# A change to a kernel

A Trainium2 kernel in raw Bass. Each change is traced through the code before it is run; then its result is given, and at the end why.

## The inputs

From the reference program:

~~~python
D_MODEL = 1024
BATCH = 1
SEQ = 1024
DEPTH = 1
DEC_BATCH = 8
DEC_SEQ = 4
PAST_LEN = 256
PAGE_SIZE = 128
HEAD_DIM = 64
W_FOX = D_MODEL // 4
W_NSA = D_MODEL // 4
W_HG = D_MODEL // 2
H_FOX = W_FOX // HEAD_DIM
H_NSA = W_NSA // HEAD_DIM
DK_HG = 128
DV_HG = 128
H_HG = W_HG // DV_HG
N_NSA_BRANCH_KV = 6
P_IN = 3 * W_FOX + H_FOX + W_NSA + N_NSA_BRANCH_KV * HEAD_DIM + 3 * H_NSA + 2 * H_HG * DK_HG + 2 * W_HG
Q_BLOCK = 128
FOX_FGATE_BIAS = 4.0
CMP_LEN = 32
CMP_STRIDE = 16
CMP_HIDDEN = 128
SLC_LEN = 64
SLC_TOPN = 16
N_LOCAL_FORCED = 2
WINDOW = 512
N_BUCKETS = 32
MAX_DIST = 128
HG_CHUNK = 64
N_EXPERTS = 16
N_GROUPS = 4
E_PER_GROUP = N_EXPERTS // N_GROUPS
TOPK = 2
D_EXPERT = 256
ALPHA = (2 * DEPTH) ** 0.25
BETA = (8 * DEPTH) ** -0.25
EPS = 1e-5
NEG = -1e30
BIG = 1e30
TINY = 1e-30
F32 = jnp.float32
kernel_name = 'hybrid_fox_nsa_hgrn2_grouped_moe_step'
~~~

The reference program's inputs, by name, type and shape:

~~~text
x_prompt: float32 [1, 1024, 1024]
x_sample: float32 [8, 4, 1024]
cache_fox_kv: float32 [1, 20, 128, 2, 4, 64]
cache_fox_logf: float32 [1, 20, 128, 4]
cache_nsa_kv: float32 [1, 20, 128, 4, 64]
state_nsa_win: float32 [1, 8, 256, 2, 64]
state_hgrn: float32 [1, 8, 4, 128, 128]
page_table: int32 [8, 2]
ln_in_g: float32 [1024]
ln_in_b: float32 [1024]
w_in: float32 [1, 1024, 3472]
b_in: float32 [1, 3472]
hg_lb_logits: float32 [1, 512]
hg_norm_g: float32 [1, 128]
nsa_cmp_w1: float32 [1, 2, 32, 64, 128]
nsa_cmp_w2: float32 [1, 2, 128, 64]
nsa_cmp_pe: float32 [1, 2, 32, 64]
rel_bias_table: float32 [32, 4]
w_out: float32 [1, 1024, 1024]
ln1_g: float32 [1, 1024]
ln1_b: float32 [1, 1024]
router_w: float32 [1024, 16]
router_bias: float32 [16]
exp_w1: float32 [1, 16, 1024, 256]
exp_w3: float32 [1, 16, 1024, 256]
exp_w2: float32 [1, 16, 256, 1024]
ln2_g: float32 [1, 1024]
ln2_b: float32 [1, 1024]
~~~

## The kernel

This version passes the check below. Parts that the changes do not touch are left out, as marked.

~~~python
import math
from contextlib import ExitStack
import numpy as np
import concourse.bass as bass
from concourse import mybir
F32 = mybir.dt.float32
I32 = mybir.dt.int32
ALU = mybir.AluOpType
ACT = mybir.ActivationFunctionType
AXX = mybir.AxisListType.X
P = 128
D = 1024
NC = D // P
SEQ = 1024
DB, DS = 8, 4
NS = DB * DS
NTOK = SEQ + NS
NT = 9
# ... lines 19 to 23 left out
HR = 64
HALVES = NE + (2 * NTOK - NE) // HR
SEG = HALVES // 4
TILES = HALVES // 2
SLOTS = HALVES * HR
NLIM = -(-NTOK // HR)
assert HALVES == 4 * SEG
ALPHA = 2 ** 0.25
EPS = 1e-5
# ... lines 33 to 41 left out
SLCW, WINW = 1151, 767
STRIPW = SLCW + WINW
HALF_GELU = NCMP + DB * NCMPS
# ... lines 45 to 50 stand in the diff
    return P if t < 8 else NS
def bucket(n):
    return n if n < 16 else min(31, 16 + int(np.float32(math.log(n / 16)) / math.log(8) * 16 + 1e-6))
CONST = {}
def shape_constants():
    parts, at = [], 0
    def put(name, a):
        nonlocal at
        full = np.zeros((P, a.shape[1]), np.float32)
# ... lines 60 to 71 left out
    q_of, bk = i // 32, i % 32
# ... lines 73 to 94 left out
    put("iota", np.tile(np.arange(P) * 1.0, (P, 1)))
    tokens = np.arange(NT)[None, :] * P + i[:, None]
    put("token_id", np.tile(np.where(tokens < NTOK, tokens, 0), (1, 2)))
# ... lines 98 to 118 left out
        self.nc, self.ctx, self.known = nc, ctx, known
        self.sems, self.count, self.at = {}, {}, {}
# ... lines 121 to 131 left out
class Engine:
    def __init__(self, ev, e, name):
        self.ev, self.e, self.name, self.jobs = ev, e, name, {}
    def stage(self, name):
        self.key = f"{name}_by_{self.name}"
    def at(self, event):
        key, n = self.ev.known[event] if self.ev.known else ("counting", 1)
        return self.ev.sem(key), n
    def own(self):
        return self.ev.sem(self.last), self.ev.count[self.last]
    def done(self, *events):
        self.last = self.key
        return self.ev.add(self.key, 1, events)
    def moved(self, key, event=None):
        return self.ev.add(key, 16, [event or key])
    def free(self, ring):
        n, depth = self.jobs.get(ring, -1) + 1, len(self.banks[ring])
        return self.at(("drained", ring, n - depth) if n >= depth else "ident_in")
    def emptied(self, ring):
        return self.at(("drained", ring, self.jobs[ring]))
    def bank(self, ring):
        n = self.jobs[ring] = self.jobs.get(ring, -1) + 1
        return self.banks[ring][n % len(self.banks[ring])]
    def filled(self, ring, *events):
        return self.done(("filled", ring, self.jobs[ring]), *events)
    def full(self, ring):
        return self.at(("filled", ring, self.jobs.get(ring, -1) + 1))
    def job(self, ring):
        return self.bank(ring)
    def drained(self, ring, *events):
        return self.done(("drained", ring, self.jobs[ring]), *events)
# ... lines 163 to 166 left out
def program(nc, ctx, I, O_, known):
    ev = Events(nc, ctx, known)
    arena = ctx.enter_context(nc.sbuf_tensor("arena", [P, 53200], F32))
    banks = {r: [ctx.enter_context(nc.psum_tensor(f"{r}{n}", [P, 512], F32))[:, :] for n in range(4)] for r in ("vec", "act")}
# ... lines 171 to 174 left out
    class Zone:
        def __init__(self, at):
            self.at = at
        def take(self, n, *shape, dt=F32):
            a = arena[:, self.at:self.at + n]
            self.at += n
            assert self.at <= 53200, self.at
            if dt is not F32:
                a = a.bitcast(dt)
            if len(shape) == 1:
                a = a.rearrange("p (a b) -> p a b", a=shape[0])
            if len(shape) == 2:
                a = a.rearrange("p (a b c) -> p a b c", a=shape[0], b=shape[1])
            return a
    def skew(base, offset, *dims):
        return bass.AP(base.tensor, base.offset + offset, [list(base.ap[0])] + [list(d) for d in dims])
    z = Zone(0)
    consts = z.take(CW)
# ... lines 193 to 199 stand in the diff
    fkv8, nkvg8 = z.take(512), z.take(400)
    GI = z.take(8 * 16, 8)
    pt_sb, tabX = z.take(16, dt=I32), z.take(H)
# ... lines 203 to 205 left out
    z = Zone(top)
# ... lines 207 to 260 left out
    X = z.take(NT * D, NT)
# ... lines 262 to 267 left out
    Ss = [zs.take(SK) for _ in range(4)]
    PTs = [zs.take(3 * (P + 16), 3) for _ in range(4)]
    fox_sums, sparse_sums = zs.take(512), zs.take(P)
    sg, sm, ss, gsel = zs.take(12), zs.take(8), zs.take(8), zs.take(4)
    assert zs.at <= attention_end, (zs.at, attention_end)
    x1T = z.take(NC * NTOK, NC)
# ... lines 274 to 280 stand in the diff
    rs, csum = zr.take(NT * NE, NT), zr.take(10 * NE, 10)
    KK = zk.take(DB * PAST, DB, NP)
    rb, rm, r1, r2, slot = (zr.take(NT * NE, NT) for _ in range(5))
# ... lines 284 to 287 left out
    c12, s12 = zr.take(2 * NT, 2), zr.take(2 * NT, 2)
    s_int, ek_int, change_int = zr.take(2 * NT, 2, dt=I32), zr.take(HALVES, dt=I32), zr.take(HALVES, dt=I32)
    row_of, tile_of, row_token = zr.take(2 * NT), zr.take(2 * NT), zr.take(TILES, dt=I32)
    row_int, tile_int = zr.take(2 * NT, dt=I32), zr.take(2 * NT, dt=I32)
    zi, zx = Zone(z.at), Zone(z.at)
    in_row, in_tile = zi.take(2 * NT * HR, 2 * NT), zi.take(2 * NT * HALVES, 2 * NT)
    rcmp = zi.take(HALVES * NE, HALVES)
# ... lines 295 to 301 stand in the diff
    ysb = [zy.take(D, 2) for _ in range(2)]
    w_blocks = [[(0, HQ + h * P, P), (P, HF + h * P, P), (2 * P, HG + h * P, P), (3 * P, HI + h * P, P)] for h in range(H)]
    w_blocks.append([x for h in range(H) for x in ((h * P, FQ + h * HD, HD), (h * P + HD, NQ + h * HD, HD))])
    w_blocks.append([(0, FK, 512)])
    w_blocks.append([(0, NKV, 396), (396, FF, 4)])
# ... lines 307 to 312 left out
    PAIRS = [(h, i, kinds) for h in range(H) for i in range(8) for kinds in (("fox", "slc"), ("win", "cmp"))]
    def unit_keys(kind, i):
        if kind == "cmp":
            return 0, min(8 * i + 7, NCMP), 1
        first = max(0, i - 4) if kind == "win" else 0
# ... lines 318 to 326 left out
    def bias_pieces(h, i, kind, a, n):
        first, L, _ = unit_keys(kind, i)
# ... lines 329 to 334 left out
        if kind == "win":
            blocks = local_blocks(i)[a > 0]
            return [(0, n, skew(strip_w[h % 2], WIN - P * i + blocks[0] * P, [2 * P, len(blocks)], [1, P]))]
# ... lines 338 to 340 left out
    def score_tiles(d):
        return Sw[d // 2 % 2] if d % 2 else S[d // 2 % 2]
    def turned_tiles(d):
# ... lines 344 to 349 stand in the diff
    x1_rows = nc.dram_tensor("x1_rows", (NTOK, D), F32, kind="Internal").ap()
    y_rows = nc.dram_tensor("y_rows", (SLOTS, D), F32, kind="Internal").ap()
    block = ctx.enter_context(nc.Block())
    def bcast(src, n):
        return bass.AP(src.tensor, src.offset, [[0, P], [1, n]])
    def after(k, n):
        return not isinstance(k, int) or k >= n
# ... lines 357 to 366 left out
    def _(e):
        E = Engine(ev, e, "sync")
        xp, xs = I["x_prompt"][0], I["x_sample"].rearrange("b t d -> (b t) d")
        for t in range(NT):
            e.dma_start(X1[:rows(t), t, :], xp[t * P:(t + 1) * P] if t < 8 else xs).then_inc(*E.moved(f"x{t}_in"))
            if t == 2:
                e.dma_start(ident, I["consts"][:, 0:P]).then_inc(*E.moved("ident_in"))
# ... lines 374 to 379 left out
        def load_w(k):
# ... lines 381 to 383 left out
            for a, c, n in ([w_blocks[0][x] for x in (1, 0, 2, 3)] if k == 0 else w_blocks[k]):
                e.dma_start(dst[:, :, a:a + n], w_view[:, :, c:c + n]).then_inc(*(E.moved(f"w{k % 2}_in", ("w_in", k)) if k else E.moved(f"first{a // P}_in", ("w_in", 0, a // P))))
        load_w(0)
        e.dma_start(consts[:, P:], I["consts"][:, P:]).then_inc(*E.moved("consts_in"))
        e.dma_start(ln_g, bcast(I["ln_in_g"], D)).then_inc(*E.moved("ln_in"))
        e.dma_start(ln_b, bcast(I["ln_in_b"], D)).then_inc(*E.moved("ln_in"))
# ... lines 390 to 399 left out
        e.wait_ge(*E.at("strip rows"))
        e.dma_start(strip_row, strip_tmp[0:H, :]).then_inc(*E.moved("strips_out", "strips stored"))
        load_w(1)
        e.wait_ge(*E.at("x_spill"))
        e.wait_ge(*E.at("strips stored"))
        for h in range(H):
            e.dma_start(strip_rows[h], bcast(strip_row[h], STRIPW)).then_inc(*E.moved("strips_spread", "strips spread"))
# ... lines 407 to 450 left out
        def load_wo(half, chunks):
            cols, name = slice(half * 512, half * 512 + 512), f"wo{half}_in"
            if chunks.start < 4:
                e.dma_start(Wo[half][0:64, chunks, :], wo_rows[0][:, chunks, cols]).then_inc(*E.moved(name))
                e.dma_start(Wo[half][64:128, chunks, :], wo_rows[1][:, chunks, cols]).then_inc(*E.moved(name))
            else:
                e.dma_start(Wo[half][:, chunks, :], wo_rows[2][:, chunks.start - 4:chunks.stop - 4, cols]).then_inc(*E.moved(name))
# ... lines 458 to 461 left out
        e.dma_start(ln_g, bcast(I["ln1_g"][0], D)).then_inc(*E.moved("ln1_in"))
        e.dma_start(ln_b, bcast(I["ln1_b"][0], D)).then_inc(*E.moved("ln1_in"))
# ... lines 464 to 474 left out
        def load_residual(t):
            e.dma_start(X[:rows(t), t, :], x_spill[:rows(t), t * D:(t + 1) * D]).then_inc(*E.moved(f"xres{t}_in"))
        load_residual(0)
        load_residual(1)
        for n in range(DB * NP):
            e.dma_start(skew(FoxK[:, n // NP, n % NP, :], 0, [DB * NP * 256, 2], [1, 256]), kvp[page_of(n)].rearrange("a p k x -> p (a k) x")).then_inc(*E.moved("fox_cache_in"))
# ... lines 481 to 490 left out
        e.wait_ge(*E.at("x1 normalised"))
        e.dma_start(ln_g, bcast(I["ln2_g"][0], D)).then_inc(*E.moved("ln2_in"))
        e.dma_start(ln_b, bcast(I["ln2_b"][0], D)).then_inc(*E.moved("ln2_in"))
        e.wait_ge(*E.at("experts known"))
# ... lines 495 to 502 left out
        e.wait_ge(*E.at("changes known"))
        def next_gate_up(j, p):
            first, second = ((stream, expert_at(stream, j), fresh_at(stream, j)) for stream in (p, 2 + p))
# ... lines 506 to 508 left out
        def next_down(j, p):
            first, second = ((stream, expert_at(stream, j), fresh_at(stream, j)) for stream in (p, 2 + p))
            e.wait_ge(msem["dn_filled"], 4 * j + 2 * p - 2)
            for stream, expert, fresh in (first, second):
# ... lines 513 to 516 left out
        with e.Fori(2, SEG) as j:
            next_gate_up(j, 0)
            next_down(j - 1, 1)
# ... lines 520 to 529 stand in the diff
        E = Engine(ev, e, "tensor")
        E.banks = banks
        mm = e.matmul
        E.stage("p1")
# ... lines 534 to 586 left out
        for n, piece in enumerate(pieces_of(0)):
            if n < 3:
                e.wait_ge(*E.at(("xT ready", n)))
# ... lines 590 to 744 left out
        def scores(d):
            h, i, kinds = PAIRS[d]
            for j, a, n in score_chunks(i, kinds):
                kind = kinds[j]
                first, L, nb = unit_keys(kind, i)
# ... lines 750 to 760 left out
        def transposes(d):
            h, i, kinds = PAIRS[d]
            e.wait_ge(*E.at(("probs", d)))
            for j, kind in enumerate(kinds):
                _, L, nb = unit_keys(kind, i)
# ... lines 766 to 772 left out
        def values(d):
# ... lines 774 to 784 left out
            else:
                bk = E.banks["summed"][0]
                first, L, nb = unit_keys("win", i)
# ... lines 788 to 1027 left out
        bk = E.bank("vec")
        n = NT * NE
        mm(bk[:, 0:n], C["before"], rm.rearrange("p t n -> p (t n)"), start=True, stop=False)
        mm(bk[:, 0:n], ones, csum[:, 0:NT, :].rearrange("p t n -> p (t n)"), start=False, stop=True)
        mm(bk[:, n:n + NE], ones, csum[:, NT, :], start=True, stop=True).then_inc(*E.filled("vec"))
        e.wait_ge(*E.free("vec"))
        bk = E.bank("vec")
        for x in range(2 * NT):
            e.wait_ge(*E.at(("rows placed", x // NT)))
# ... lines 1037 to 1042 stand in the diff
                e.wait_ge(msem["xt_by_act"], k)
                e.wait_ge(msem["xt_by_vec"], k)
            for half in range(2):
                for c in range(4):
                    last = e.transpose(xt_bank[half][:, c * P:(c + 1) * P], xg[buffer][:, 4 * half + c, :], ident)
                last.then_inc(msem["xt_filled"], 1)
        def turn_hidden(k, b):
# ... lines 1050 to 1052 left out
            e.transpose(ht_bank[:, P:2 * P], hid[b][:, P:2 * P], ident).then_inc(msem["ht_filled"], 1)
# ... lines 1054 to 1065 left out
        def down(k, j, p):
# ... lines 1067 to 1069 left out
            for half, done in enumerate(("y_left", "y_right")):
                e.wait_ge(msem[done], k + 1)
                for f in range(2):
                    for g in range(2):
                        o, slot = slice(HR * g, HR * g + HR), (2 * g + p + 1) % 4
                        last = mm(dn_bank[half][o], hT[p][:, f, o], Wd[:, slot, f, half * 512:(half + 1) * 512], start=f == 0, stop=f == 1)
                last.then_inc(msem["dn_filled"], 1)
# ... lines 1077 to 1082 stand in the diff
            gate_up(2 * i + 1, i, 1)
            down(2 * i, i, 0)
            turn_rows(2 * i + 3, 1, 1 if odd else 3)
            turn_hidden(2 * i + 1, 1)
            gate_up(2 * i + 2, i + 1, 0)
            down(2 * i + 1, i, 1)
        two_tiles(0, False)
        with e.Fori(0, SEG // 2 - 1) as i:
            two_tiles(2 * i + 1, True)
            two_tiles(2 * i + 2, False)
        turn_hidden(TILES - 2, 0)
        gate_up(TILES - 1, SEG - 1, 1)
# ... lines 1095 to 1113 stand in the diff
        E.banks = banks
        act = e.activation
        def roots(g):
            r = rstd[:, GROUPS[g][0]:GROUPS[g][-1] + 1]
            e.wait_ge(*E.at(("variances", "ln0", g)))
            act(r, r, ACT.Sqrt).then_inc(*E.done(("rstd", "ln0", g)))
        def turned(g, rings=("vec", "act")):
            a, n = GROUPS[g][0] * P, sum(rows(t) for t in GROUPS[g])
            for c in range(NC):
                ring = "act" if c % 2 else "vec"
                if ring in rings:
                    e.wait_ge(*E.full(ring))
                    bk = E.job(ring)
                    act(xT[:, c, a:a + n], bk[:, 0:n], ACT.Identity, bias=lncol[:, 1, c:c + 1], scale=lncol[:, 0, c:c + 1]).then_inc(*E.drained(ring, ("xT ready", g)))
# ... lines 1128 to 1134 left out
        e.wait_ge(*E.at(("eps", 0)))
        act(rstd[:, 0:1], eps_col, ACT.Sqrt).then_inc(*E.done("root table"))
        for a in range(0, STRIPW, 512):
# ... lines 1138 to 1140 left out
            act(strip_tmp[0:H, a:a + n], bk[0:H, 0:n], ACT.Identity, scale=-1.0).then_inc(*E.drained("act", "strip rows"))
# ... lines 1142 to 1150 left out
        def projected(k, m, third):
# ... lines 1152 to 1154 left out
            if k < H:
                dst = (HQs, HZ, HY)[m][k % 2]
                act(dst[:, a:a + n], bk[:, 0:n], ACT.Identity, bias=bcol[:, 4 * m + k:4 * m + k + 1]).then_inc(*E.drained("act", ("projected", k, m)))
# ... lines 1158 to 1163 left out
            last.then_inc(*E.drained("act", "QT ready"))
        def softplus(h):
# ... lines 1166 to 1168 left out
            act(ke, ke, ACT.Exp, scale=-1.0).then_inc(*E.done())
            e.wait_ge(*E.own())
            act(ke, ke, ACT.Ln, bias=1.0).then_inc(*E.done(("softplus", h)))
# ... lines 1172 to 1246 left out
        act(LF, LF, ACT.Exp, scale=-1.0).then_inc(*E.done())
        e.wait_ge(*E.own())
        act(LF, LF, ACT.Ln, bias=1.0).then_inc(*E.done("fox softplus"))
# ... lines 1250 to 1266 left out
        def sums(d):
            h, i, _ = PAIRS[d]
# ... lines 1269 to 1271 left out
        for it in range(n + 3):
# ... lines 1273 to 1278 left out
            if 0 <= d < n:
                h, i, kinds = PAIRS[d]
                for j, kind in enumerate(kinds):
                    _, L, nb = unit_keys(kind, i)
# ... lines 1283 to 1292 left out
            if it < n:
                h, i, kinds = PAIRS[it]
                for j, kind in enumerate(kinds):
                    _, L, _ = unit_keys(kind, i)
# ... lines 1297 to 1300 left out
        def rstd_of(tag, t):
            r = rstd[:rows(t), t:t + 1]
            e.wait_ge(*E.at(("variance", tag, t)))
            act(r, r, ACT.Ln).then_inc(*E.done())
            e.wait_ge(*E.own())
            act(r, r, ACT.Exp, scale=-0.5).then_inc(*E.done(("rstd", tag, t)))
# ... lines 1307 to 1316 left out
        def sample_exps():
            for k in range(4):
                e.wait_ge(*E.at(("sample scores", k)))
                x = Ss[k][:, 0:(SK if k < 3 else NCMPS)]
                act(x, x, ACT.Exp, bias=sm[:, k:k + 1], accum_out=ss[:, k:k + 1]).then_inc(*E.done(("sample exp", k)))
        def sample_probs_turned():
            for k in range(4):
                e.wait_ge(*E.full("act"))
                bk = E.job("act")
                if k < 3:
                    e.copy(PTs[k][:, 0:2, 0:P], bk[:, 0:2 * P].rearrange("p (c n) -> p c n", c=2)).then_inc(*E.done())
                    e.copy(PTs[k][:NS, 2, 0:P], bk[:NS, 2 * P:3 * P]).then_inc(*E.drained("act"))
# ... lines 1329 to 1375 left out
        def gate_exp(k, b):
# ... lines 1377 to 1379 left out
            act(eb[b], gu_bank[b][:, 0:FE], ACT.Exp, scale=-1.0).then_inc(msem["exp_done"], 1)
        def hidden_turned(k, b):
            e.wait_ge(msem["ht_filled"], k + 1)
            e.copy(hT[b], ht_bank[:, 0:2 * P].rearrange("p (c n) -> p c n", c=2)).then_inc(msem["ht_done"], 1)
        e.wait_ge(*E.at("row tokens"))
# ... lines 1385 to 1404 stand in the diff
        E.banks = banks
        tt, ts, stt, cp = e.tensor_tensor, e.tensor_scalar, e.scalar_tensor_tensor, e.tensor_copy
        def transposed(dst, tag, tiles=range(NT)):
            for t in tiles:
                r = rows(t)
                e.wait_ge(*E.full("vec"))
                bk = E.job("vec")
# ... lines 1412 to 1417 stand in the diff
                r = rows(t)
                e.wait_ge(*E.at(f"x{t}_in"))
                for half in range(2):
                    e.bn_stats(stats[:r, t, 6 * half:6 * half + 6], X1[:r, t, 512 * half:512 * half + 512]).then_inc(*E.done())
            e.wait_ge(*E.own())
            for t in tiles:
                r = rows(t)
                e.bn_aggr(mv[:r, t, :], stats[:r, t, :]).then_inc(*E.done())
# ... lines 1426 to 1429 left out
            ts(r, mv[:, tiles[0]:tiles[-1] + 1, 1], EPS, None, ALU.add).then_inc(*E.done(("variances", "ln0", g)))
            e.wait_ge(*E.at(("rstd", "ln0", g)))
            e.reciprocal(r, r).then_inc(*E.done())
            e.wait_ge(*E.own())
            for t in tiles:
                x, r = X1[:rows(t), t, :], rows(t)
                ts(x, x, mv[:r, t, 0:1], rstd[:r, t:t + 1], ALU.subtract, ALU.mult).then_inc(*E.done(("x normal", t)))
        e.wait_ge(*E.at("ln_in"))
        def gain_and_shift(g):
            e.wait_ge(*E.at(("x transposed pe", g)))
            for t in GROUPS[g]:
                x, r = X1[:rows(t), t, :], rows(t)
                tt(x, x, ln_g[:r], ALU.mult).then_inc(*E.done())
                e.wait_ge(*E.own())
                tt(x, x, ln_b[:r], ALU.add).then_inc(*E.done(("x scaled", t)))
# ... lines 1445 to 1449 left out
        for c in range(0, NC, 2):
            e.wait_ge(*E.full("vec"))
            bk = E.job("vec")
            ts(xT[:, c, a:a + n], bk[:, 0:n], lncol[:, 0, c:c + 1], lncol[:, 1, c:c + 1], ALU.mult, ALU.add).then_inc(*E.drained("vec", "xT by vec"))
# ... lines 1454 to 1460 left out
        e.memset(skew(reset, 0, [P, 8]), 0.0).then_inc(*E.done())
        e.memset(skew(reset, SEQ, [DS, DB]), 0.0).then_inc(*E.done())
        e.wait_ge(*E.at("attn_in"))
        ts(bcolq[:, 1, :], bcolq[:, 0, :], -HD ** -0.5, None, ALU.mult).then_inc(*E.done())
        e.wait_ge(*E.own())
        ts(bcolq[:, 0, :], bcolq[:, 0, :], HD ** -0.5, None, ALU.mult).then_inc(*E.done("bcolq ready"))
# ... lines 1467 to 1469 left out
        for h in range(H):
# ... lines 1471 to 1475 left out
            stt(lev[0], hz, 0.0, ke, ALU.min, ALU.subtract).then_inc(*E.done())
            e.wait_ge(*E.own())
            tt(hk, lev[0], hz, ALU.subtract).then_inc(*E.done(("g-z", h)))
# ... lines 1479 to 1710 left out
        def add_halves(d):
            h, i, _ = PAIRS[d]
# ... lines 1713 to 1721 left out
        for it in range(n + 3):
# ... lines 1723 to 1775 left out
        def sample_scores():
            e.wait_ge(*E.own())
            for k in range(4):
                w = SK if k < 3 else NCMPS
                bias = f_bias if k == 0 else s_bias[:, 0:SK] if k < 3 else s_bias[:, SK:SKC]
# ... lines 1781 to 1843 left out
        def step(ins, *ev_):
            ins.then_inc(*E.done(*ev_))
            e.wait_ge(*E.own())
# ... lines 1847 to 1853 left out
        def route(tiles):
# ... lines 1855 to 1871 left out
            limit = gm_.rearrange("p t g -> p (t g)").unsqueeze(2).to_broadcast([P, 4 * n, 4])
# ... lines 1873 to 1923 left out
        bk = E.job("vec")
# ... lines 1925 to 1937 left out
        tt(slot, bk[:, 0:NT * NE].rearrange("p (t n) -> p t n", n=NE), cnt.unsqueeze(1).to_broadcast(b3), ALU.add).then_inc(*E.drained("vec"))
# ... lines 1939 to 1943 left out
        i18 = s_int.rearrange("p n t -> p (n t)")
        step(cp(i18, s18))
        for dst, whole, op, by in ((tile_of, tile_int, ALU.logical_shift_right, 6), (row_of, row_int, ALU.bitwise_and, HR - 1)):
            step(ts(whole, i18, by, None, op))
            step(cp(dst, whole))
        for n in range(2):
            x = slice(n * NT, (n + 1) * NT)
            for dst, width, at in ((in_tile, HALVES, tile_of), (in_row, HR, row_of)):
                w = [P, NT, width]
                step(tt(dst[:, x], C["iota"][:, 0:width].unsqueeze(1).to_broadcast(w), at[:, x].unsqueeze(2).to_broadcast(w), ALU.is_equal))
                if dst is in_tile:
                    step(tt(dst[:, x], dst[:, x], C["token_id"][:, x].unsqueeze(2).to_broadcast(w), ALU.mult))
            E.ev.at[("rows placed", n)] = (E.key, E.ev.count[E.key])
        step(tt(change[:, 1:], ek[:, 1:], ek[:, 0:HALVES - 1], ALU.not_equal))
        step(cp(change_int[:, 1:], change[:, 1:]), "changes known")
        e.wait_ge(*E.full("vec"))
        bk = E.job("vec")
# ... lines 1961 to 1966 stand in the diff
        step(tt(rt1, c12[:, 0, :], c12[:, 1, :], ALU.add))
        step(ts(rt1, rt1, TINY, None, ALU.max))
        step(e.reciprocal(rt1, rt1))
        step(stt(c12, c12, 1 / ALPHA, rt1.unsqueeze(1).to_broadcast([P, 2, NT]), ALU.mult, ALU.mult), "weights known")
        def rows_turned(k, b):
# ... lines 1972 to 1974 left out
            cp(xgT[b][:, 4:8, :], xt_bank[1].rearrange("p (c n) -> p c n", c=4)).then_inc(msem["xt_by_vec"], 1)
        def silu(k, b):
            g, u = gu_bank[b][:, 0:FE], gu_bank[b][:, FE:]
            e.wait_ge(msem["exp_done"], k + 1)
            ts(eb[b], eb[b], 1.0, None, ALU.add).then_inc(msem["silu_steps"], 1)
            e.wait_ge(msem["silu_steps"], 3 * k + 1)
            e.reciprocal(eb[b], eb[b]).then_inc(msem["silu_steps"], 1)
            e.wait_ge(msem["silu_steps"], 3 * k + 2)
            tt(eb[b], eb[b], g, ALU.mult).then_inc(msem["silu_steps"], 1)
            e.wait_ge(msem["silu_steps"], 3 * k + 3)
            tt(hid[b], eb[b], u, ALU.mult).then_inc(msem["hidden_done"], 1)
# ... lines 1986 to 2036 stand in the diff
        tt = e.tensor_tensor
        e.dma_start(tab33[0:32, :], I["rel_bias_table"]).then_inc(*E.moved("tab_in"))
        e.dma_start(tab33[32:33, :], I["masked_row"]).then_inc(*E.moved("tab_in"))
        e.dma_start(onehot[0:33, :], I["bucket_rows"]).then_inc(*E.moved("tab_in"))
        for t in range(NT):
            e.wait_ge(*E.at(("x scaled", t)))
            e.dma_start(x_spill[:rows(t), t * D:(t + 1) * D], X1[:rows(t), t, :]).then_inc(*E.moved("x_spill"))
        E.stage("hgrn")
        for h in range(H):
# ... lines 2046 to 2057 left out
            e.dma_start(O_["new_hgrn_p"][0, 0, h], Sall[:, 8, :]).then_inc(*E.moved("hgrn_out", ("states stored", h)))
            e.wait_ge(*E.at(("new states", h)))
            e.dma_start(O_["new_hgrn_s"][0, :, h].rearrange("b d v -> d b v"), VM).then_inc(*E.moved("hgrn_out", ("states stored", h)))
        E.stage("p2b")
        for b in range(DB):
            e.dma_start(O_["new_nsa_win_s"][0, b, 0:PAST - DS].rearrange("t k d -> t (k d)"), I["state_nsa_win"][0, b, DS:].rearrange("t k d -> t (k d)")).then_inc(*E.moved("kv_out"))
        e.wait_ge(*E.at("fkv ready"))
        e.wait_ge(*E.at("nkvg ready"))
        e.wait_ge(*E.at("LF ready"))
        e.dma_start(O_["new_fox_kv_p"][0, 0].rearrange("(t p) k h d -> p t (k h d)", p=P), fkv).then_inc(*E.moved("kv_out"))
        e.dma_start(O_["new_nsa_kv_p"][0, 0].rearrange("(t p) k d -> p t (k d)", p=P), nkvg[:, :, 0:256]).then_inc(*E.moved("kv_out"))
        e.dma_start(O_["new_nsa_win_p"][0, 0].rearrange("(t p) k d -> p t (k d)", p=P), nkvg[:, 4:8, 256:384]).then_inc(*E.moved("kv_out"))
        e.dma_start(O_["new_fox_logf_p"][0, 0].rearrange("(t p) h -> p t h", p=P), LF[:, 0:8, :]).then_inc(*E.moved("kv_out"))
        e.dma_start(O_["new_fox_kv_s"][0].rearrange("b t k h d -> (b t) (k h d)"), fkv8[:NS]).then_inc(*E.moved("kv_out"))
        e.dma_start(O_["new_nsa_kv_s"][0].rearrange("b t k d -> (b t) (k d)"), nkvg8[:NS, 0:256]).then_inc(*E.moved("kv_out"))
        e.dma_start(O_["new_fox_logf_s"][0].rearrange("b t h -> (b t) h"), LF[:NS, 8, :]).then_inc(*E.moved("kv_out"))
        for b in range(DB):
            e.dma_start(O_["new_nsa_win_s"][0, b, PAST - DS:].rearrange("t k d -> t (k d)"), nkvg8[DS * b:DS * b + DS, 256:384]).then_inc(*E.moved("kv_out"))
        E.stage("attn")
        for d, (h, i, kinds) in enumerate(PAIRS):
            if d % 16 == 0:
                if h == 0:
                    e.wait_ge(*E.at(("cumf", h)))
                    tt(foxdiag[h % 2], cumf[h % 2].rearrange("p (t k) -> p t k", t=8), C["diagmask"].unsqueeze(1).to_broadcast([P, 8, P]), ALU.add).then_inc(*E.done(("foxdiag", h)))
            if d % 16 == 9 and h + 1 < H:
                e.wait_ge(*E.at(("cumf", h + 1)))
                tt(foxdiag[(h + 1) % 2], cumf[(h + 1) % 2].rearrange("p (t k) -> p t k", t=8), C["diagmask"].unsqueeze(1).to_broadcast([P, 8, P]), ALU.add).then_inc(*E.done(("foxdiag", h + 1)))
# ... lines 2085 to 2087 left out
        e.wait_ge(*E.at(("states stored", H - 1)))
        for x in (QS, QSall, QN, LFn, *(p[:, :, P:] for p in PTs)):
            e.memset(x, 0.0).then_inc(*E.done("sample zeros"))
        E.stage("moe")
        for t in range(NT):
            e.wait_ge(*E.at(("x1", t)))
            e.dma_start(x1_rows[t * P:t * P + rows(t)], X[:rows(t), t, :]).then_inc(*E.moved("x1_stored", "x1 stored"))
        def fetch(k):
            e.indirect_dma_start(xg[k % 4].rearrange("p c n -> p (c n)"), None, x1_rows,
                                 bass.IndirectOffsetOnAxis(ap=row_token[:, k % 2 * SEG + k // 2:k % 2 * SEG + k // 2 + 1], axis=0)).then_inc(msem[f"x{k % 2}_loaded"], 16)
# ... lines 2098 to 2106 stand in the diff
        fetch(1)
        for k in range(TILES):
# ... lines 2109 to 2130 stand in the diff
           ("new_hgrn_p", (1, 1, H, P, P)), ("new_fox_kv_s", (1, DB, DS, 2, H, HD)), ("new_fox_logf_s", (1, DB, DS, H)),
           ("new_nsa_kv_s", (1, DB, DS, 4, HD)), ("new_nsa_win_s", (1, DB, PAST, 2, HD)), ("new_hgrn_s", (1, DB, H, P, P))]
def kernel(**inputs):
# ... lines 2134 to 2138 left out
    known = None
    for _ in range(2):
        nc = bacc.Bacc("TRN2", target_bir_lowering=False, num_devices=1)
        t_in = {n: nc.dram_tensor(f"in_{n}", a.shape, mybir.dt.from_np(a.dtype), kind="ExternalInput").ap() for n, a in arrays.items()}
        t_out = {n: nc.dram_tensor(f"out_{n}", s, F32, kind="ExternalOutput").ap() for n, s in OUTPUTS}
        known = build(nc, t_in, t_out, known)
    r = run_bass_kernel_spmd(nc, [{f"in_{n}": a for n, a in arrays.items()}], core_ids=[0])
    return tuple(r.results[0][f"out_{n}"] for n, _ in OUTPUTS)
~~~

## The check

Each version is built for the chip and then run in the instruction-level simulator with its race detector on. The run must end, and the outputs must be finite and agree with the reference within bounds. A version can fail by a data race, a semaphore race, a deadlock, NaN or inf, wrong values, a read of memory that it has not written, or a refusal by the build. The simulator fills memory that was never written with NaN and refuses most reads of bytes that still belong to an earlier tile.

## Change 1, to the kernel above

~~~diff
--- before.py
+++ after.py
@@ -45,6 +45,7 @@
 GELU = 2 * HALF_GELU
 WINDOWS = NTOK // 16 + 16 * DB - 1
 ROUTED = (range(0, 4), range(4, 6), range(6, 9))
+FIRST = 17
 SK = PAST + NS
 SKC = SK + NCMPS
 def rows(t):
@@ -193,7 +194,7 @@
     C = {n: consts[:, a:a + w] for n, (a, w) in CONST.items()}
     ident, ones = C["ident"], C["ones"]
     ln_g, ln_b = z.take(D), z.take(D)
-    eps_col = z.take(1)
+    eps_col, eps_out = z.take(1), z.take(1)
     stats, mv, rstd = z.take(NT * 12, NT), z.take(NT * 2, NT), z.take(NT)
     LF, GT, tmp9 = z.take(NT * 4, NT), z.take(NT * 12, NT), z.take(NT * 16, NT)
     QTs = z.take(H * NS, H)
@@ -274,7 +275,7 @@
     Wgu = Zone(z.at - 4096).take(4 * NC * 512, 4, NC)
     z.take(3 * NC * 512)
     Wd = Zone(body - 4 * NTOK).take(4 * 2 * D, 4, 2)
-    gathered = Zone(z.at - 12288).take(8 * D, 8)
+    pair = [[X[:, 4 + 2 * (n % 2) + m, :] if n < 7 else X[:, 2 * (n - 7) + m, :] for m in range(2)] for n in range(NT)]
     rbias, rw = zr.take(NE), zr.take(NC * 32, NC)
     zk = Zone(53200 - DB * PAST)
     assert zr.at <= zk.at
@@ -295,7 +296,14 @@
     hid, hT = [zx.take(FE) for _ in range(2)], [zx.take(2 * P, 2) for _ in range(2)]
     eb = [zx.take(FE) for _ in range(2)]
     xg = [X[:, n, :].rearrange("p (c n) -> p c n", c=NC) for n in range(4)]
-    weigh = zx.take(2 * NT * P, 2, NT)
+    in_turn, before_it, upto = (zx.take(TILES * 8, TILES) for _ in range(3))
+    in_place, ordered = zx.take(8 * P, 8), zx.take(8 * 40, 8, 5)
+    marks = ordered.rearrange("p t v n -> p (t v n)")[:, 0:TILES * 8]
+    turn_slot = zx.take(2 * NT)
+    turn, over_turn, totals, starts = zx.take(2 * NT), zx.take(2 * NT), zx.take(TILES), zx.take(TILES)
+    last_turn, place, place_tile, place_row = (zx.take(8) for _ in range(4))
+    place_int, tile8_int, row8_int = (zx.take(8, dt=I32) for _ in range(3))
+    order_int, order_c = zx.take(24, 3, dt=I32), zx.take(16, 2)
     assert zx.at <= attention_end + NC * D + 824
     zy = Zone(body + 4 * NTOK + NT * D)
     xgT = [zy.take(D, NC) for _ in range(2)]
@@ -344,6 +352,7 @@
         return PTw if d % 2 else PT
     xt_bank, ht_bank = (banks["act"][0], banks["vec"][0]), banks["act"][1]
     gu_bank, dn_bank = (banks["vec"][1], banks["vec"][2]), (banks["act"][2], banks["vec"][3])
+    order_bank = banks["act"][3]
     msem = {n: ctx.enter_context(nc.semaphore(f"moe_{n}")) for n in
             ("x0_loaded", "x1_loaded", "gu0_loaded", "gu1_loaded", "gu2_loaded", "gu3_loaded", "d0_loaded", "d1_loaded", "d2_loaded", "d3_loaded", "xt_filled", "xt_by_act", "xt_by_vec", "gu_filled", "exp_done",
              "silu_steps", "hidden_done", "ht_filled", "ht_done", "dn_filled", "y_left", "y_right", "y0_stored", "y1_stored")}
@@ -520,10 +529,10 @@
             next_gate_up(j, 1)
             next_down(j, 0)
         next_down(SEG - 1, 1)
-        yp, ys = O_["y_prompt"][0], O_["y_sample"].rearrange("b t d -> (b t) d")
-        for t in range(NT):
-            e.wait_ge(*E.at(("y normalised", t)))
-            e.dma_start(yp[t * P:(t + 1) * P] if t < 8 else ys, X[:rows(t), t, :]).then_inc(*E.moved("y_out"))
+        e.wait_ge(*E.at(("y normalised", 8)))
+        e.dma_start(O_["y_sample"].rearrange("b t d -> (b t) d"), pair[8][1][:NS]).then_inc(*E.moved("y_out"))
+        for n in range(5, 8):
+            e.wait_ge(*E.at(("rows out", n)))
         e.wait_ge(*E.at("y_out"))
     @block.tensor
     def _(e):
@@ -1037,6 +1046,12 @@
             for g in range(2):
                 last = mm(bk[HR * g:HR * g + HR, 0:TILES], in_row[:, x, :], in_tile[:, x, TILES * g:TILES * (g + 1)], start=x == 0, stop=x == 2 * NT - 1)
         last.then_inc(*E.filled("vec"))
+        e.wait_ge(*E.emptied("act"))
+        e.wait_ge(*E.at("turns counted"))
+        n = TILES * 8
+        mm(order_bank[:, 0:n], C["before"], in_turn.rearrange("p k t -> p (k t)"), start=True, stop=False)
+        mm(order_bank[:, 0:n], ones, before_it.rearrange("p k t -> p (k t)"), start=False, stop=True)
+        mm(order_bank[:, n:n + TILES], ones, upto[:, :, 7], start=True, stop=True).then_inc(*E.done("turns summed"))
         def turn_rows(k, b, buffer):
             e.wait_ge(msem[f"x{b}_loaded"], 8 * k - 8 * b + 16)
             if after(k, 1):
@@ -1077,6 +1092,10 @@
         turn_rows(0, 0, 0)
         turn_rows(1, 1, 1)
         gate_up(0, 0, 0)
+        e.wait_ge(*E.at("places known"))
+        for t in range(8):
+            last = mm(order_bank[:, 256:296], in_place[:, t, :], ordered[:, t].rearrange("p v n -> p (v n)"), start=t == 0, stop=t == 7)
+        last.then_inc(*E.done("order known"))
         def two_tiles(i, odd):
             turn_rows(2 * i + 2, 0, 0 if odd else 2)
             turn_hidden(2 * i, 0)
@@ -1095,19 +1114,6 @@
         down(TILES - 2, SEG - 1, 0)
         turn_hidden(TILES - 1, 1)
         down(TILES - 1, SEG - 1, 1)
-        E.stage("combine")
-        e.wait_ge(*E.at("weights spread"))
-        e.wait_ge(msem["y_right"], TILES + 1)
-        for t in range(NT):
-            r = rows(t)
-            e.wait_ge(*E.at(("gathered", t)))
-            for half in range(2):
-                o = slice(half * 512, half * 512 + 512)
-                e.wait_ge(*E.free("vec"))
-                bk = E.bank("vec")
-                for n in range(2):
-                    last = mm(bk[:r], weigh[:r, n, t, 0:r], gathered[:r, 2 * (t % 4) + n, o], start=n == 0, stop=n == 1)
-                last.then_inc(*E.filled("vec", ("combined", t)))
     @block.scalar
     def _(e):
         E = Engine(ev, e, "scalar")
@@ -1385,20 +1391,33 @@
         rows_turned(0, 0)
         rows_turned(1, 1)
         gate_exp(0, 0)
+        def deviation(n):
+            r = P if n < 8 else NS
+            e.wait_ge(*E.at(("variance", "ln2", n)))
+            act(rstd[:r, n:n + 1], mv[:r, n, 1:2], ACT.Sqrt, bias=eps_out[:r]).then_inc(*E.done(("deviation", n)))
         def two_tiles(i):
             for b in range(2):
                 k = 2 * i + 1 + b
                 rows_turned(k + 1, b)
                 hidden_turned(k - 1, b)
+                if isinstance(k, int) and k >= FIRST + 2:
+                    deviation(k - FIRST - 2)
                 gate_exp(k, 1 - b)
         two_tiles(0)
-        with e.Fori(1, TILES // 2 - 1) as i:
+        with e.Fori(1, FIRST // 2 + 1) as i:
+            two_tiles(i)
+        for i in range(FIRST // 2 + 1, TILES // 2 - 1):
             two_tiles(i)
         hidden_turned(TILES - 2, 0)
+        deviation(TILES - FIRST - 3)
         gate_exp(TILES - 1, 1)
         hidden_turned(TILES - 1, 1)
-        for t in range(NT):
-            rstd_of("ln2", t)
+        for n in range(TILES - FIRST - 2, NT):
+            if n >= 6:
+                r, scale = (P, order_c[:, 0, n:n + 1]) if n < 8 else (NS, c12[:NS, 0, n:n + 1])
+                e.wait_ge(*E.at(("gathered", n)))
+                act(pair[n][0][:r], pair[n][0][:r], ACT.Copy, scale=scale).then_inc(*E.done(("first weighed", n)))
+            deviation(n)
     @block.vector
     def _(e):
         E = Engine(ev, e, "vector")
@@ -1412,6 +1431,7 @@
                 cp(dst[:, 0:4, t * P:t * P + r], bk.rearrange("p (c n) -> p c n", c=4)[:, :, 0:r]).then_inc(*E.drained("vec", tag))
         E.stage("ln0")
         e.memset(eps_col, EPS).then_inc(*E.done(("eps", 0)))
+        e.memset(eps_out, EPS / ALPHA ** 2).then_inc(*E.done(("eps", 1)))
         e.memset(mv, 1.0).then_inc(*E.done())
         for g, tiles in enumerate(GROUPS):
             for t in tiles:
@@ -1961,6 +1981,24 @@
         cp(row_token, bk[:, 0:TILES]).then_inc(*E.drained("vec", "row tokens"))
         for n in ("hidden_done", "ht_done", "y_left", "y_right"):
             e.sem_inc(msem[n], 1)
+        step(ts(over_turn, tile_of, float(SEG), 1.0 - 2 * SEG, ALU.is_ge, ALU.mult))
+        step(stt(turn, tile_of, 2.0, over_turn, ALU.mult, ALU.add))
+        for limit, less in ((2 * SEG, 2 * SEG + 1), (3 * SEG, 2 * SEG - 1)):
+            step(ts(over_turn, tile_of, float(limit), -float(less), ALU.is_ge, ALU.mult))
+            step(tt(turn, turn, over_turn, ALU.add))
+        step(tt(last_turn, turn[:, 0:8], turn[:, NT:NT + 8], ALU.max))
+        e.memset(marks, 1.0).then_inc(*E.done())
+        e.wait_ge(*E.own())
+        e.memset(skew(marks, 0, [8, TILES]), 0.0).then_inc(*E.done())
+        step(ts(over_turn, tile_of, 2.0 * SEG, float(HR), ALU.is_ge, ALU.mult))
+        step(stt(over_turn, turn, float(P), over_turn, ALU.mult, ALU.add))
+        step(tt(turn_slot, over_turn, row_of, ALU.add))
+        step(cp(i18, turn_slot))
+        slots = turn_slot.rearrange("p (n t) -> p n t", n=2)
+        w = [P, TILES, 8]
+        step(tt(in_turn, C["iota"][:, 0:TILES].unsqueeze(2).to_broadcast(w), last_turn.unsqueeze(1).to_broadcast(w), ALU.is_equal))
+        step(e.tensor_tensor_scan(upto.rearrange("p k t -> p (k t)"), marks, in_turn.rearrange("p k t -> p (k t)"), 0.0, ALU.mult, ALU.add))
+        step(tt(before_it, upto, in_turn, ALU.subtract), "turns counted")
         for n, r in enumerate((r1, r2)):
             step(tt(rb, r, rs, ALU.mult))
             step(e.tensor_reduce(c12[:, n, :], rb, AXX, ALU.add))
@@ -1986,51 +2024,78 @@
         def output(k, b, buffer):
             rows_ = xg[buffer].rearrange("p c n -> p (c n)")
             if after(k, 2):
-                e.wait_ge(msem[f"y{b}_stored"], 16 * k - 16 * b)
+                e.wait_ge(msem[f"y{b}_stored"], 8 * k - 8 * b)
             for half, done in enumerate(("y_left", "y_right")):
                 e.wait_ge(msem["dn_filled"], 2 * k + 1 + half)
                 stt(ysb[b][:, half, :], rows_[:, half * 512:half * 512 + 512], ALPHA, dn_bank[half], ALU.mult, ALU.add).then_inc(msem[done], 1)
+        def places():
+            w = [P, TILES, 8]
+            e.wait_ge(*E.at("turns summed"))
+            step(cp(totals, order_bank[:, TILES * 8:TILES * 9]))
+            step(e.tensor_tensor_scan(starts, ones[:, 0:TILES], totals, 0.0, ALU.mult, ALU.add))
+            step(tt(starts, starts, totals, ALU.subtract))
+            step(tt(before_it, order_bank[:, 0:TILES * 8].rearrange("p (k t) -> p k t", t=8), starts.unsqueeze(2).to_broadcast(w), ALU.add))
+            step(tt(before_it, before_it, in_turn, ALU.mult))
+            step(e.tensor_reduce(place, before_it.rearrange("p k t -> p t k"), AXX, ALU.add))
+            step(cp(place_int, place))
+            step(ts(tile8_int, place_int, 7, None, ALU.logical_shift_right))
+            step(ts(row8_int, place_int, P - 1, None, ALU.bitwise_and))
+            step(cp(place_tile, tile8_int))
+            step(cp(place_row, row8_int))
+            w = [P, 8, P]
+            step(tt(in_place, C["iota"].unsqueeze(1).to_broadcast(w), place_row.unsqueeze(2).to_broadcast(w), ALU.is_equal))
+            w = [P, 8, 8]
+            for v, column in enumerate((C["token_id"], slots[:, 0], slots[:, 1], c12[:, 0], c12[:, 1])):
+                step(tt(ordered[:, :, v, :], C["iota"][:, 0:8].unsqueeze(1).to_broadcast(w), place_tile.unsqueeze(2).to_broadcast(w), ALU.is_equal))
+                step(tt(ordered[:, :, v, :], ordered[:, :, v, :], column[:, 0:8].unsqueeze(2).to_broadcast(w), ALU.mult))
+            E.ev.at["places known"] = (E.key, E.ev.count[E.key])
+        def finish(n):
+            r = P if n < 8 else NS
+            a, b = (x[:r] for x in pair[n])
+            c = order_c[:, :, n:n + 1] if n < 8 else c12[:NS, :, n:n + 1]
+            e.wait_ge(*E.at(("gathered", n)))
+            if n < 6:
+                step(ts(a, a, c[:, 0], None, ALU.mult))
+            else:
+                e.wait_ge(*E.at(("first weighed", n)))
+            step(stt(b, b, c[:, 1], a, ALU.mult, ALU.add))
+            for half in range(2):
+                e.bn_stats(stats[:r, n, 6 * half:6 * half + 6], b[:, 512 * half:512 * half + 512]).then_inc(*E.done())
+            e.wait_ge(*E.own())
+            step(e.bn_aggr(mv[:r, n, :], stats[:r, n, :]), ("variance", "ln2", n))
+            if n == 0:
+                e.wait_ge(*E.at("ln2_in"))
+            step(stt(b, b, mv[:r, n, 0:1], ln_g[:r], ALU.subtract, ALU.mult))
+            e.wait_ge(*E.at(("deviation", n)))
+            step(e.reciprocal(rstd[:r, n:n + 1], rstd[:r, n:n + 1]))
+            step(stt(b, b, rstd[:r, n:n + 1], ln_b[:r], ALU.mult, ALU.add), ("y normalised", n))
         rows_turned(0, 0)
         rows_turned(1, 1)
+        places()
         silu(0, 0)
+        e.wait_ge(*E.at("order known"))
+        step(cp(order_int, order_bank[:, 256:280].rearrange("p (v n) -> p v n", v=3)))
+        step(cp(order_c, order_bank[:, 280:296].rearrange("p (v n) -> p v n", v=2)), "order ready")
         def two_tiles(i, odd):
             for b in range(2):
                 k = 2 * i + 1 + b
                 rows_turned(k + 1, b)
+                if isinstance(k, int) and k >= FIRST + 2:
+                    finish(k - FIRST - 2)
                 silu(k, 1 - b)
                 output(k - 1, b, 2 * odd + b)
         two_tiles(0, False)
-        with e.Fori(0, TILES // 4 - 1) as i:
+        with e.Fori(0, FIRST // 4) as i:
             two_tiles(2 * i + 1, True)
             two_tiles(2 * i + 2, False)
+        for i in range(FIRST // 2 + 1, TILES // 2 - 1):
+            two_tiles(i, i % 2 == 1)
+        finish(TILES - FIRST - 3)
         silu(TILES - 1, 1)
         output(TILES - 2, 0, 2)
         output(TILES - 1, 1, 3)
-        E.stage("combine")
-        def last_step(t):
-            x, r = X[:rows(t), t, :], rows(t)
-            e.wait_ge(*E.at(("rstd", "ln2", t)))
-            stt(x, x, rstd[:r, t:t + 1], ln_b[:r], ALU.mult, ALU.add).then_inc(*E.done(("y normalised", t)))
-        e.wait_ge(*E.at("ln2_in"))
-        for t in range(NT):
-            r, sums = rows(t), []
-            for half in range(2):
-                e.wait_ge(*E.full("vec"))
-                sums.append(E.job("vec"))
-                e.bn_stats(stats[:r, t, 6 * half:6 * half + 6], sums[half][:r]).then_inc(*E.done())
-            e.wait_ge(*E.own())
-            e.bn_aggr(mv[:r, t, :], stats[:r, t, :]).then_inc(*E.done())
-            e.wait_ge(*E.own())
-            ts(rstd[:r, t:t + 1], mv[:r, t, 1:2], EPS / ALPHA ** 2, None, ALU.add).then_inc(*E.done(("variance", "ln2", t)))
-            E.jobs["vec"] -= 1
-            for half in range(2):
-                o = slice(half * 512, half * 512 + 512)
-                stt(X[:r, t, o], sums[half][:r], mv[:r, t, 0:1], ln_g[:r, o], ALU.subtract, ALU.mult).then_inc(*E.drained("vec"))
-                E.jobs["vec"] += 1 - half
-            e.wait_ge(*E.own())
-            if t:
-                last_step(t - 1)
-        last_step(NT - 1)
+        for n in range(TILES - FIRST - 2, NT):
+            finish(n)
     @block.gpsimd
     def _(e):
         E = Engine(ev, e, "gpsimd")
@@ -2098,9 +2163,17 @@
         def store(k):
             e.wait_ge(msem["y_left"], k + 2)
             e.wait_ge(msem["y_right"], k + 2)
-            for g in range(2):
-                at = HR * ((2 * g + k % 2) * SEG + k // 2)
-                e.dma_start(y_rows[at:at + HR].rearrange("p (c n) -> p c n", c=2), ysb[k % 2][HR * g:HR * g + HR]).then_inc(msem[f"y{k % 2}_stored"], 16)
+            e.dma_start(y_rows[k * P:(k + 1) * P].rearrange("p (c n) -> p c n", c=2), ysb[k % 2]).then_inc(msem[f"y{k % 2}_stored"], 16)
+        def stored(k):
+            for m in (k - 1, k):
+                e.wait_ge(msem[f"y{m % 2}_stored"], 16 * (m // 2 + 1))
+        def gather(n, r, slots):
+            done = min(FIRST + n, TILES) * P
+            for m in range(2):
+                e.indirect_dma_start(pair[n][m][:r], None, y_rows[0:done], bass.IndirectOffsetOnAxis(ap=slots[:r, m, n:n + 1], axis=0)).then_inc(*E.moved(f"gather{n % 3}", ("gathered", n)))
+        def scatter(n):
+            e.wait_ge(*E.at(("y normalised", n)))
+            e.indirect_dma_start(O_["y_prompt"][0], bass.IndirectOffsetOnAxis(ap=order_int[:, 0, n:n + 1], axis=0), pair[n][1], None).then_inc(*E.moved(f"scatter{n % 3}", ("rows out", n)))
         e.wait_ge(*E.at("row tokens"))
         e.wait_ge(*E.at("x1 stored"))
         fetch(0)
@@ -2109,22 +2182,27 @@
             if k + 2 < TILES:
                 e.wait_ge(msem["xt_filled"], 2 * k + 2)
                 fetch(k + 2)
+            if k >= FIRST + 3:
+                scatter(k - FIRST - 3)
+            if k == FIRST + 1:
+                e.wait_ge(*E.at("order ready"))
+            if k >= FIRST + 1:
+                stored(k - 2)
+                if k >= FIRST + 3:
+                    e.wait_ge(*E.at(("rows out", k - FIRST - 3)))
+                gather(k - FIRST - 1, P, order_int[:, 1:3])
             if k:
                 store(k - 1)
-            if k == 3:
-                e.wait_ge(*E.at("weights known"))
-            if 3 <= k < 3 + NT:
-                for n in range(2):
-                    e.tensor_scalar(weigh[:, n, k - 3, :], ident, c12[:, n, k - 3:k - 2], None, ALU.mult).then_inc(*E.done("weights spread"))
+        scatter(TILES - FIRST - 3)
         store(TILES - 1)
-        for b in range(2):
-            e.wait_ge(msem[f"y{b}_stored"], 32 * (TILES // 2))
-        for t in range(NT):
-            if t >= 4:
-                e.wait_ge(*E.at(("combined", t - 4)))
-            for n in range(2):
-                e.indirect_dma_start(gathered[:rows(t), 2 * (t % 4) + n, :], None, y_rows,
-                                     bass.IndirectOffsetOnAxis(ap=s_int[:rows(t), n, t:t + 1], axis=0)).then_inc(*E.moved(f"gather{t % 4}", ("gathered", t)))
+        e.wait_ge(*E.at(("rows out", TILES - FIRST - 3)))
+        stored(TILES - 2)
+        gather(TILES - FIRST - 1, P, order_int[:, 1:3])
+        stored(TILES - 1)
+        gather(TILES - FIRST, P, order_int[:, 1:3])
+        gather(NT - 1, NS, s_int)
+        for n in range(TILES - FIRST - 2, NT - 1):
+            scatter(n)
     return dict(ev.at)
 OUTPUTS = [("y_prompt", (1, SEQ, D)), ("y_sample", (DB, DS, D)), ("new_fox_kv_p", (1, 1, SEQ, 2, H, HD)),
            ("new_fox_logf_p", (1, 1, SEQ, H)), ("new_nsa_kv_p", (1, 1, SEQ, 4, HD)), ("new_nsa_win_p", (1, 1, WIN, 2, HD)),
~~~

### Trace

1. The diff in order.
- FIRST = 17 is new. `eps_out` is one more float in the low zone.
- `gathered` is dropped. `pair` maps n<7 to X rows 4..7, n=7 to X 0,1 and n=8 to X 2,3.
- `weigh` is dropped for `in_turn`, `before_it`, `upto`, `in_place`, `ordered` and small tiles. `order_bank` = act[3].
- Sync stores only the sample rows and waits for "rows out" 5..7.
- PE gets two ordering matmul groups and loses its combine stage.
- ScalarE gets `deviation` and weighs the first row for n>=6.
- VectorE gets the turn arithmetic, `places`, `finish` and a partly unrolled loop. The `y{b}_stored` wait is halved.
- GpSimd stores one whole tile per k, gathers from k=18, and scatters `y_prompt` rows. Semaphores are `gather{n%3}` and `scatter{n%3}`.

2. Constants. HALVES = 16+2096//64 = 48, SEG = 12, TILES = 24, SLOTS = 3072. Tile k holds halves (2g+k%2)*12+k//2. The turn of half h must be 2h, 2h-23, 2h-48 or 2h-71 for the four streams. The code adds -23 at h>=12, -25 at >=24 and -23 at >=36, giving exactly these. The slot is turn*128 + 64*(h>=24) + row, which matches `y_rows[k*P:(k+1)*P]` with `ysb` row 64g+r.

3. Space. zx: hid/hT/eb end at 1536, `in_turn` 1728, `before_it` 1920, `upto` 2112, `in_place` 3136, `ordered` 3456, small tiles to 3654. The old end was 1536+2304 = 3840, so that assert holds. The shift by `eps_out` is one word; its slack in other zones cannot be formed from printed lines.

4. Do the new zx tiles overwrite live zi tiles? `in_tile` spans 1152..2016 and PE reads it. VectorE writes `in_turn` only after `cp(row_token, ...)`, which follows the full wait on the last matmul reading it. `rcmp` is used up before that too. Closed.

5. Ordering arithmetic. `marks` is 1 except at every eighth position, so the scan counts over t inside each k. `before` @ `in_turn` counts earlier partitions of the same t; `ones` @ `before_it` counts all tokens of smaller t. Adding `starts` gives a permutation of 0..1023. The third matmul's start in columns 192..215 clears bits, not the finished data in 0..191. The later group uses 256..295, 40 columns = 5*8. `order_int` reads 24 and `order_c` reads 16. `places` reads the bank before "places known", and PE writes after it.

6. Is `order_bank` free? PE waits for `emptied("act")`; the fixed banks are act 0,1,2 and vec 0,1,2,3, so act[3] has no other user.

7. Does gather(n) find all its rows stored? At most (24-T)*128 tokens have last turn >= T. With T=17+n, at least 1024-(7-n)*128 = (n+1)*128 tokens finish earlier. This covers batch n exactly, whatever the routing. Indices stay below `done`.

8. Store waits. k=18: `stored(16)` asks y1>=128 (tiles 1..15) and y0>=144 (0..16), all issued. gather(0) reads tiles 0..16, and store(17) lies outside. k=20: tiles up to 18 for done=19. Tail: `stored(22)` for done=23, `stored(23)` for 24. `output` waits 8k-8b: 16 at k=2, one store of 16 per tile. Exact.

9. Buffer reuse. k=20: scatter(0), wait "rows out" 0, gather(2) into X 4,5. k=23: scatter(3), gather(5) into X 6,7. Tail: scatter(4), wait for its rows, gather(6) into X 4,5. X 0..3 are refilled after `store(23)` waited y_left and y_right >= 25, so outputs 20..23 have read them.

10. Loop coverage. VectorE Fori(0,4) covers pairs 1..8, then 9 and 10. ScalarE Fori(1,9), then 9 and 10. finish and deviation 0..3 run at k=19..22, 4 before tile 23, 5..8 after. finish(0) at k=19 needs gather(0) at GpSimd trip 18, which needs output(16), done in VectorE trip 17. No cycle. `deviation(n)` waits for the variance, which `finish` emits before waiting for it. The tail is acyclic too.

11. `finish` has an own wait between dependent VectorE operations. Its [P,1] scalars have landed before use. `deviation` is sqrt(var + EPS/ALPHA²), then reciprocal. `ln2_in` is waited at n=0. For n>=6 ScalarE weighs row 0 and "first weighed" guards it.

12. Do two gathers in flight share a semaphore? gather0: 0,3,6; gather1: 1,4,7; gather2: 2,5,8. gather(3) follows scatter(0), whose "y normalised" 0 implies gather(0) landed. gather(6) follows scatter(3), and gather(7) follows scatter(4). gather(8) needs gather(5) waited. After gather(5) at k=23 the queue runs `store(22)`, `scatter(4)`, `store(23)`, the wait for "rows out" 4, `stored(22)`, gather(6), `stored(23)`, gather(7), `gather(NT - 1, NS, s_int)`. None of these waits needs `finish(5)` or "gathered" 5. VectorE reaches `output(TILES - 1, 1, 3)` before `finish(5)`, so y_right >= 25 says nothing about it either.

13. Values: gather2 gets 32 from n=2, 64 from n=5, 96 from n=8. `finish(5)` waits gather2 >= 64. With gather(5) and gather(8) both outstanding, completions of gather(8) can fill the 64. The Trainium skill's DMA page names this hazard for two DMAs sharing one semaphore and asks for one per slot in flight. Does the finished store(23) order them? That page has each engine's increment land after earlier writes of that engine, so on silicon the data of gather(5) is probably down. No semaphore says so, however, and issue order is not completion order. The increments have no wait between them.

14. Scatter semaphores: 5, 6, 7 reuse those of 2, 3, 4, all waited by GpSimd. Scatters 5..7 overlap in time on `y_prompt` but name distinct rows. A detector taking the whole access pattern could object; with actual rows it is clean.

15. Weighing. Arithmetic, slots, buffers and progress close. The fault left is `gather{n%3}` for n=5 and n=8, which lacks the wait every other reuse has. It is a semaphore race by structure, though in time gather(5) likely finishes first. The overlapping scatters rank behind it. The forecast is a semaphore race on gather2, with real doubt over whether queue order through store(23) is accepted.

Verdict before the run: it fails with a semaphore race (chance of passing: 50 in 100).

### Result

The version passed the check. It also gave the right result on a Trainium2 chip.

## Why change 1 passed

A near version failed with a semaphore race:

~~~text
SemaphoreRace: Activation (I-8267) waits for semaphore $203 gather0 >= 128, which can be met by Pool (I-11840) (incremented it to 112), Pool (I-11843) (incremented it to 128) and also by Pool (I-11854) (incremented it to 144), Pool (I-11857) (incremented it to 160): on hardware the wait may pass after either.
~~~

From that version to this one:

~~~diff
--- before.py
+++ after.py
@@ -532,5 +532,5 @@
         e.wait_ge(*E.at(("y normalised", 8)))
         e.dma_start(O_["y_sample"].rearrange("b t d -> (b t) d"), pair[8][1][:NS]).then_inc(*E.moved("y_out"))
-        for n in range(6, 8):
+        for n in range(5, 8):
             e.wait_ge(*E.at(("rows out", n)))
         e.wait_ge(*E.at("y_out"))
@@ -2171,8 +2171,8 @@
             done = min(FIRST + n, TILES) * P
             for m in range(2):
-                e.indirect_dma_start(pair[n][m][:r], None, y_rows[0:done], bass.IndirectOffsetOnAxis(ap=slots[:r, m, n:n + 1], axis=0)).then_inc(*E.moved(f"gather{n % 2}", ("gathered", n)))
+                e.indirect_dma_start(pair[n][m][:r], None, y_rows[0:done], bass.IndirectOffsetOnAxis(ap=slots[:r, m, n:n + 1], axis=0)).then_inc(*E.moved(f"gather{n % 3}", ("gathered", n)))
         def scatter(n):
             e.wait_ge(*E.at(("y normalised", n)))
-            e.indirect_dma_start(O_["y_prompt"][0], bass.IndirectOffsetOnAxis(ap=order_int[:, 0, n:n + 1], axis=0), pair[n][1], None).then_inc(*E.moved(f"scatter{n % 2}", ("rows out", n)))
+            e.indirect_dma_start(O_["y_prompt"][0], bass.IndirectOffsetOnAxis(ap=order_int[:, 0, n:n + 1], axis=0), pair[n][1], None).then_inc(*E.moved(f"scatter{n % 3}", ("rows out", n)))
         e.wait_ge(*E.at("row tokens"))
         e.wait_ge(*E.at("x1 stored"))
~~~

The riskiest place is the tail, where three gathers are issued with no wait on any of their completions in between. In the near version, `gather{n % 2}` put gathers 0, 2, 4, 6 and 8 on gather0. Each adds 32, so gather 6 brings it to 112 and 128, and gather 8 to 144 and 160. These are the message's numbers, and the Activation wait is likely the one before "first weighed" 6. Nothing between them waits for gather 6. With `gather{n % 3}`, gathers 6, 7 and 8 use three semaphores.

The closest remaining reuse is gather2, for gathers 5 and 8. After gather 5, GpSimd issues `store(22)`, `scatter(4)` and `store(23)`. It waits for "rows out" 4 and, through `stored(TILES - 1)`, for store 23 in full before issuing gather 8. The deciding rule is the Trainium skill's DMA page: on SWDGE all 16 engines post an increment, and each is a strongly ordered write that lands only after every earlier write from that engine. Gather 5's increments therefore landed first. That the checker applies this same rule is likely; no message says so.

Scatters 5, 6 and 7 are likewise separated by `scatter{n % 3}`. `range(5, 8)` waits for each, because scatter 7's semaphore no longer counts scatter 5.

The trace in hindsight. Step 13 went wrong. It found store 23, then said "No semaphore says so" and "The increments have no wait between them". Both are false: `stored(TILES - 1)` waits for `y1_stored` in full, and GpSimd issues gather 8 only after it. Store 23 was issued from the same engine after gather 5, and the strong-ordering rule turns its full count into proof that gather 5's increments are down. This is completion order, not issue order.

Step 12 looked for an order only through `finish(5)` and "gathered" 5. It assumed that a consumer must wait, and left out what the waits on "rows out" 4 and store 23 prove about older DMAs on the queue. Step 15 repeated this as a missing wait. The printed tail, `store(TILES - 1)` and later `stored(TILES - 1)` before `gather(NT - 1, NS, s_int)`, would have shown it. The second concern, overlapping scatters in step 14, is present in this passing version. Steps 5, 7 and 9 hold.

To carry over. When SWDGE transfers rotate over few semaphores, check for each reuse whether the issuing engine has waited for the earlier transfer, for a step that follows the consumer's wait on it, or for the full count of a later SWDGE transfer that all 16 engines complete in order. Reuses with none of these, such as gathers 6 and 8 of the near version, race if a wait can be met by the increments of either transfer.
